# A change to a kernel

A Trainium2 kernel in raw Bass. Each change is traced through the code before it is run; then its result is given, and at the end why.

## The inputs

From the reference program:

~~~python
D_MODEL = 1024
BATCH = 1
SEQ = 512
DEPTH = 2
HGRN_HEADS = 4
HGRN_DK = D_MODEL // (2 * HGRN_HEADS)
HGRN_DV = D_MODEL // (2 * HGRN_HEADS)
RET_HEADS = 4
RET_DK = D_MODEL // (2 * RET_HEADS)
RET_DV = D_MODEL // (2 * RET_HEADS)
LIN_CHUNK = 64
EVEN_COLS = [HGRN_HEADS * HGRN_DK, HGRN_HEADS * HGRN_DK, HGRN_HEADS * HGRN_DV, HGRN_HEADS * HGRN_DV,
             RET_HEADS * RET_DK, RET_HEADS * RET_DK, RET_HEADS * RET_DV, RET_HEADS * RET_DV]
EVEN_MIX_OUT = HGRN_HEADS * HGRN_DV + RET_HEADS * RET_DV
NSA_HD = 64
NSA_HEADS = D_MODEL // NSA_HD
NSA_KV_GROUPS = 2
CMP_BLOCK = 32
CMP_STRIDE = 16
SLC_BLOCK = 64
SLC_TOPN = 16
WINDOW = 512
Q_BLOCK = 128
KVW = NSA_KV_GROUPS * NSA_HD
ODD_COLS = [NSA_HEADS * NSA_HD, KVW, KVW, KVW, KVW, KVW, KVW, 3 * NSA_HEADS]
FFN_HIDDEN = ((8 * D_MODEL // 3 + 255) // 256) * 256
N_EVEN = (DEPTH + 1) // 2
N_ODD = DEPTH // 2
RMS_EPS = 1e-6
NEG_INF = -1e30
FORCE_SCORE = 1e9
GRID_W = 64
CTX_LEN = 256
HEAD_DIM = 64
def setup_inputs(seed=0):
    out = dict(first_inputs(seed))
    for name, value in second_inputs(seed + 1).items():
        if name != "x":
            out[name + "_2"] = value
    return out
def setup_inputs(seed=0):
    import zlib
    import numpy as np
    out = dict(_drawn_inputs(seed))
    spreads = {}
    factors = {'ffn_norm': 2.9,
     'final_norm': 2.957,
     'hgrn_lower_bounds': 8.0,
     'hgrn_out_norm': 5.912,
     'ret_out_norm': 5.916,
     'cmp_pos_k': 64.0,
     'ctx_2': 4.413,
     'ada_b_2': 2.771,
     'diff_lambda_2': 8.0,
     'diff_subln_g_2': 64.0,
     'q_norm_g_2': 39.863,
     'k_norm_g_2': 34.915,
     'conv_b_2': 23.494,
     'cmp_pos_v': 7.491,
     'cmp_w1_k': 4.456,
     'cmp_w2_k': 4.784}
    for name, (base, spread) in spreads.items():
        noise = np.random.default_rng([zlib.crc32(name.encode()), seed]).standard_normal(out[name].shape)
        drawn = base * np.exp(spread * noise) if base else spread * noise
        out[name] = __import__('jax').numpy.asarray(drawn.astype(out[name].dtype))
    for name, factor in factors.items():
        out[name] = (out[name] * factor).astype(out[name].dtype)
    return out
~~~

## The kernel

This version passes the check below. Parts that the changes do not touch are left out, as marked.

~~~python
from contextlib import ExitStack
import numpy as np
import concourse.bass as bass
from concourse import mybir
F32 = mybir.dt.float32
F32R = mybir.dt.float32r
U32 = mybir.dt.uint32
ACT = mybir.ActivationFunctionType
ALU = mybir.AluOpType
AX = mybir.AxisListType
P = 128
T = 512
TT = T // P
D = 1024
KT = D // P
# ... lines 16 to 39 left out
PAIR0, PAIRS, UNITS = {}, {}, 0
for _name, _n in PLAN:
    PAIR0[_name], PAIRS[_name] = UNITS // 2, _n // 2
    UNITS += _n
LAST_PAIR = UNITS // 2 - 1
# ... lines 45 to 57 left out
def with_ada(name, first=0):
# ... lines 59 to 83 left out
    at, before = 0, {}
    for name, _ in PLAN:
        before[name] = at
        at += step(name)
    return before
HIDDEN_BEFORE = counts_before(lambda n: 8 if n[:3] == "mlp" and "up" in n or n == "conv_in"
# ... lines 90 to 101 left out
ATT_CTX = 8
# ... lines 103 to 107 left out
TURNS = [[j] if j < 16 else [16 + 2 * (j - 16), 17 + 2 * (j - 16)] for j in range(ATT_JOBS)]
# ... lines 109 to 115 left out
def program(nc, dram, out):
    with ExitStack() as ctx:
# ... lines 118 to 140 left out
        h_hi, h_lo = sb("h_hi", [P, KT, T], F32R), sb("h_lo", [P, KT, T], F32R)
# ... lines 142 to 146 left out
        w_hi = [sb(f"w_hi{s}", [P, KT, P], F32R) for s in range(2)]
        w_lo = [sb(f"w_lo{s}", [P, KT, P], F32R) for s in range(2)]
# ... lines 149 to 155 left out
        ARENA = cursor[0]
        banks = ctx.enter_context(nc.psum_tensor("banks", [P, 8, T], F32))
        psum = [banks[:, b, :] for b in range(8)]
# ... lines 159 to 168 left out
        F = overlay("ffn_", [("act", [P, 2, T]), ("hid", [P, 2, T])])
# ... lines 170 to 192 left out
        S, end = place("nsa_", ARENA, [
            ("qs", [P, NSA_HEADS, T], F32R), ("ks", [P, 2, 2, 2, T], F32R), ("tmp", [P, 2, T], F32),
            ("raw", [P, 2, T], F32), ("r2", [P, 2, 2, T], F32), ("flat", [P, 2, CMP_STRIDE, 2, NC], F32),
            ("v", [P, 2, TT, 2, NSA_D], F32), ("vz", [P, 4, 2, NSA_D], F32), ("kc", [P, 2, 2, NCP], F32R),
            ("gates", [P, TT, 48], F32), ("hid_k", [NSA_D, 2 * NC], F32), ("hid_v", [NSA_D, 2, 4, NCP], F32),
            ("cm", [P, 16], F32), ("cr", [P, 16], F32), ("nm", [P, 2, 2], F32), ("sum", [P, 2, 2], F32),
# ... lines 199 to 224 left out
        c_row = place("rows_", ARENA + 28 * 4 * T, [("c", [P, 2, D], F32)])[0]["c"]
# ... lines 226 to 232 left out
        B2 = overlay("attn_", keep)
# ... lines 234 to 242 left out
        C = overlay("conv_", [("u", [P, T + 2]), ("c", [P, T]), ("y", [P, KT, T]), ("hid", [P, 2, T])])
# ... lines 244 to 246 left out
        w_hi_done, w_lo_done = sem("w_hi_done"), sem("w_lo_done")
        unit_done = sem("unit_done")
        bank_free = [sem(f"bank_free{s}") for s in range(2)]
# ... lines 250 to 253 left out
        c_silu, c_hi, c_ready = sem("c_silu"), sem("c_hi"), sem("c_ready")
# ... lines 255 to 272 left out
        nsa_in, att_in, ctx_in, ctx_h = sem("nsa_in"), sem("att_in"), sem("ctx_in"), sem("ctx_h")
# ... lines 274 to 315 left out
        def rope_raw(kind, m):
            return {"aq": B2["aq"][:, m, :], "ak": B2["ak"][:, m, :], "bq": B2["bq"][:, m, :],
                    "bk": B3["bkt"][:]}[kind]
        token_r = aux[:, 56:60]
        def half_cols(half):
            return slice(T // 2 * half, T // 2 * half + T // 2)
# ... lines 322 to 325 left out
        def centred_before(r, half, step):
            return step * (2 * (r - 5) + half)
        def stat_half(half):
# ... lines 329 to 334 stand in the diff
            if r == 4:
                return modcol(1, k), modcol(0, k)
            return modcol(3 * r - 11, k), aux[:, 8 * r - 8 + k:8 * r - 7 + k]
        rope_cos = B3["ctx"][:].rearrange("p k t -> p (k t)").rearrange("p (b t) -> p b t", t=T)
        def rope_scale(u):
            return B2["ao"][:, u, :] if u < 4 else B2["bk"][:, 0, :]
# ... lines 341 to 344 left out
        def taken(kind, m):
            u = ATT_UNITS.index((kind, m))
            return bank_free[u % 2], PAIR0["attn_in"] + u // 2 + 1
        block = ctx.enter_context(nc.Block())
        @block.sync
        def _(sp):
# ... lines 351 to 358 left out
            with sp.Fori(1, LAST_PAIR + 1) as i:
                for s in range(2):
                    sp.wait_ge(w_lo_done, 2 * i + s - 1)
                    sp.dma_start(w_raw[s][:], dram["weights"][bass.ds(2 * i + s, 1)].rearrange(
                        "a p (k n) -> p (a k) n", n=P)).then_inc(w_loaded[s], 16)
            for half in range(2):
                for c in range(4):
                    sp.wait_ge(x_new, 4 * KT + KT * half + 2 * c + 2)
                    sp.dma_start(out[2 * c * P:(2 * c + 2) * P, half_cols(half)].rearrange("(k p) t -> p k t", p=P),
                                 x[:, 2 * c:2 * c + 2, half_cols(half)]).then_inc(out_done, 16)
            sp.wait_ge(out_done, 16 * KT)
        @block.gpsimd
        def _(pool):
# ... lines 372 to 387 left out
            def centred_sums(r, tiles=range(KT)):
# ... lines 389 to 391 left out
                for k in tiles:
                    if 0 < k < KT - 2:
                        for src, acc, done, base, _, _ in both:
                            pool.wait_ge(done, base + k + 1)
                            landed(pool.tensor_tensor(acc[:], src[:, 0, :] if k == 1 else acc[:], src[:, k, :], ALU.add))
                    if k == KT - 2:
                        for half in range(2):
                            cols = half_cols(half)
                            for src, acc, _, _, done, base in both:
                                pool.wait_ge(done, 2 * (base + half) + 1)
# ... lines 402 to 410 left out
            def nsa_side():
# ... lines 412 to 431 left out
                def head_bias(m):
                    if m == 0:
                        pool.wait_ge(vt_done, 2)
                    else:
                        pool.wait_ge(unit_done, 2 * p0 + 14)
# ... lines 437 to 513 left out
        def _(act):
# ... lines 515 to 521 left out
            def split_hi(i, s):
                act.wait_ge(w_loaded[s], 16 * i + 16)
                if not isinstance(i, int) or i > 0:
                    act.wait_ge(unit_done, 2 * i + s - 1)
                act.activation(w_hi[s][:], w_raw[s][:], ACT.Copy).then_inc(w_hi_done, 1)
            def split_hi_to(slot, i, s, done):
                act.wait_ge(w_loaded[s], 16 * i + 16)
                act.wait_ge(unit_done, done)
                act.activation(w_hi[slot][:], w_raw[s][:], ACT.Copy).then_inc(w_hi_done, 1)
            def split_next(i, s):
                if s == 0:
                    split_hi(i, 1)
                elif not isinstance(i, int) or i < LAST_PAIR:
                    split_hi(i + 1, 0)
            def load_ada(name, i, first):
                if with_ada(name, first):
                    a = i - ada_skipped(name)
                    if not isinstance(a, int) or a > 0:
                        act.wait_ge(ada_done, a)
                    act.dma_start(ada_raw[:], dram["ada"][bass.ds(a - ada_who(name)[1], 1)].rearrange("a p d -> p (a d)"))\
                       .then_inc(ada_loaded, 16)
            def silu_of_rows(rows, n):
                act.wait_ge(row_in, 16 * n)
                act.activation(rows, rows, ACT.Silu).then_inc(c_silu, 1)
            def pairs(name, body, first=0, count=None):
                p0 = PAIR0[name] + first
                p1 = PAIR0[name] + PAIRS[name] if count is None else p0 + count
                if p0 == 0:
                    for s in range(2):
                        split_next(0, s)
                        body(0, s, s)
                    p0 = 1
                tail = p1 - 1 == LAST_PAIR
                with act.Fori(p0, p1 - tail) as i:
                    for s in range(2):
                        split_next(i, s)
                        if s == 0:
                            load_ada(name, i, first)
                        body(i, s, 2 * (i - PAIR0[name]) + s)
                if tail:
                    for s in range(2):
                        split_next(LAST_PAIR, s)
                        body(LAST_PAIR, s, 2 * (LAST_PAIR - PAIR0[name]) + s)
            def pairs_ahead(name, body, first=0, count=None, table=False):
                p0 = PAIR0[name] + first
                p1 = PAIR0[name] + PAIRS[name] if count is None else p0 + count
# ... lines 568 to 588 left out
                def body(i, s, m):
                    if r > 4:
                        act.wait_ge(xc_done, 6 * (r - 5) + m + 1)
                    else:
                        act.wait_ge(bank_free[s], i + 1)
                    act.activation(N["sq"][:, bass.ds(m, 1), :], (N["xc"] if r > 4 else x)[:, bass.ds(m, 1), :],
                                   ACT.Square).then_inc(sq_done, 1)
                return body
            def scaled_squares(r, gain):
                def body(i, s, m):
                    act.wait_ge(bank_free[s], i + 1)
                    xm = x[:, bass.ds(m, 1), :]
                    act.activation(h_hi[:, bass.ds(m, 1), :], xm, ACT.Copy,
                                   scale=vec[:, bass.ds(VEC[gain] + m, 1)]).then_inc(y_hi, 1)
                    act.activation(N["sq"][:, bass.ds(m, 1), :], xm, ACT.Square).then_inc(sq_done, 1)
# ... lines 604 to 615 left out
            def load_nsa_tables():
                act.wait_ge(unit_done, 2 * PAIR0["nsa_in"])
# ... lines 618 to 638 left out
            def head_squares(n):
                o, osq, _ = head(n)
                act.wait_ge(o_sum, n + 1)
                act.activation(o, psum[2 + n % 4], ACT.Copy).then_inc(o_sq, 1)
# ... lines 643 to 649 left out
            def head_high(n):
                act.wait_ge(o_done, n + 1)
                act.activation(g_hi[:, n, :], A["o"][:, n % 2, :], ACT.Copy).then_inc(o_hi, 1)
            def first_high(k):
                act.wait_ge(x_in[k // 2], 16)
                act.activation(h_hi[:, k, :], x[:, k, :], ACT.Copy, scale=v("mix0", k)).then_inc(y_hi, 1)
# ... lines 656 to 687 left out
            for u in range(1, MIX_UNITS):
# ... lines 689 to 725 left out
                if u == 31:
                    head_squares(7)
                    act.dma_start(c_row[:], dram["c_rows"].rearrange("p (n d) -> p n d", d=D)).then_inc(row_in, 16)
# ... lines 729 to 753 left out
            def ffn(layer, groups, after=None):
                for g, w in enumerate(groups):
                    name = f"ffn{layer}_up{g}"
                    def gate(i, s, m, base=HIDDEN_BEFORE[name]):
                        if s == 0:
                            act.wait_ge(bank_free[0], i + 1)
                            act.activation(F["act"][:, 0, :], F["act"][:, 1, :], ACT.Silu).then_inc(gate_act, 1)
                        else:
                            h = i - PAIR0[name]
                            act.wait_ge(hid_done, base + h + 1)
# ... lines 764 to 776 left out
            act.activation(S5["gw_hi"][:], S4["gw"][:], ACT.Copy).then_inc(gw_hi, 1)
            def keys_high(b):
                act.wait_ge(bank_free[b], p0 + 3)
                for g in range(2):
                    for half in range(2):
                        act.activation(S["ks"][64 * half:64 * half + 64, b, 0, g, :],
                                       S["tmp"][64 * g:64 * g + 64, b, :], ACT.Copy).then_inc(k_hi, 1)
            def queries_high(m):
                act.wait_ge(bank_free[m % 2], p0 + 4 + m // 2)
                for half in range(2):
                    rows = slice(64 * half, 64 * half + 64)
                    act.activation(S["qs"][rows, 2 * m + half, :], S["tmp"][rows, m % 2, :], ACT.Copy).then_inc(q_hi, 1)
# ... lines 789 to 795 left out
            for u in range(2, 14):
# ... lines 797 to 813 left out
                if u == 7:
                    act.wait_ge(cmp_out, 1)
                    act.activation(S["kc"][:, 0, :, 0:NC], psum[6][:, 0:2 * NC].rearrange("p (g n) -> p g n", g=2),
                                   ACT.Copy).then_inc(kc_hi, 1)
# ... lines 818 to 827 left out
            for j in range(NSA_JOBS + 2):
# ... lines 829 to 836 left out
                if j > 1:
                    i = j - 2
                    W = P * ((i // 2) % TT + 1)
                    for b in range(2):
# ... lines 841 to 843 left out
                        act.activation(turned_probs(i)[:, b, 0:W], psum[6 + b][:, 0:W], ACT.Copy).then_inc(n_tk, 1)
# ... lines 845 to 853 left out
                if j > 1:
# ... lines 855 to 857 left out
                    if i % 8 == 2 and i > 8:
                        m = i // 8 - 1
                        act.wait_ge(n_o, 8 * (m + 1))
                        act.activation(g_hi[:, m, :], psum[m % 2], ACT.Copy).then_inc(n_hi, 1)
            act.wait_ge(n_o, NSA_JOBS)
            act.activation(g_hi[:, 7, :], psum[1], ACT.Copy).then_inc(n_hi, 1)
            def load_row():
                act.dma_start(c_row[:, 0, :], dram["c_rows"][:, 0:D]).then_inc(row_in, 16)
# ... lines 866 to 879 left out
            def close_halves(name, r, body):
                i = PAIR0[name] + PAIRS[name] - 1
                more = i < LAST_PAIR
                def square(half, s):
                    cols = half_cols(half)
# ... lines 885 to 901 left out
                def chunk(half, c):
                    cols, two = half_cols(half), slice(2 * c, 2 * c + 2)
# ... lines 904 to 913 left out
                    if more:
                        act.wait_ge(h_mod, halves_before(r, half, KT) + 2 * c + 2)
                        act.activation(h_hi[:, two, cols], N["sq"][:, two, cols], ACT.Copy).then_inc(y_hi, 1)
                m = 2 * (PAIRS[name] - 2)
                split_hi(i - 1, 1)
                split_hi(i, 0)
                body(i - 1, 0, m)
                split_hi_to(2, i, 1, 2 * i - 1)
                if more:
                    split_hi_to(1, i + 1, 0, 2 * i)
                body(i - 1, 1, m + 1)
                if more:
                    split_hi_to(3, i + 1, 1, 2 * i)
# ... lines 927 to 929 left out
                if more:
                    split_hi_to(0, i + 2, 0, 2 * i + 1)
                square(1, 0)
                if more:
# ... lines 934 to 936 left out
                if not more:
                    chunk(0, 0)
                chunk(0, 1)
                if more:
                    chunk(0, 2)
                root_half(1)
                if not more:
# ... lines 944 to 962 stand in the diff
                               scale=ln_cols[:, bass.ds(24 + m, 1)]).then_inc(x_new, 1)
            p0 = PAIR0["attn_in"]
            settle_first(p0, 0, 0)
            settle_first(p0, 1, 1)
            act.wait_ge(unit_done, 2 * p0)
            for k in range(KT):
                act.wait_ge(ctx_h, k + 1)
                act.activation(g_hi[:, k, 0:CTX], B3["ctx"][:, k, :], ACT.Copy).then_inc(c_hi, 1)
# ... lines 971 to 986 left out
            def copy_keys(n):
                g, half = n // 2, n % 2
                act.wait_ge(rope_done, len(ROPE_TILES))
# ... lines 990 to 997 stand in the diff
                if 5 <= u < 10:
                    square_rows(u - 5)
                if u == 6:
                    act.wait_ge(lam_sum, 1)
                    act.activation(B2["lam"][:, 0:2], psum[7][:, 0:2], ACT.Exp).then_inc(lam_exp, 1)
# ... lines 1003 to 1010 left out
            def exponentials(j, b):
                act.wait_ge(a_max, 2 * j + b + 1)
                e = B4["e"][:, j % 3, b, :]
                act.activation(e, e, ACT.Exp, bias=B2["nm"][:, j % 2, b:b + 1], scale=-1.0,
                               accum_out=B2["sum"][:, j % 2, b:b + 1]).then_inc(a_exp, 1)
            def copy_lot(t):
# ... lines 1017 to 1021 left out
                act.activation(probs(t), turned, ACT.Copy).then_inc(a_tk, 1)
                if O_READY_AT.get(t) is not None:
# ... lines 1024 to 1026 left out
                    act.activation(dst, psum[u % 2], ACT.Copy).then_inc(a_hi, 1)
# ... lines 1028 to 1053 left out
            def head_high(h):
                act.wait_ge(f_o, h + 1)
                act.activation(g_hi[:, h, :], B4["o"][:, h % 2, :], ACT.Copy).then_inc(f_hi, 1)
# ... lines 1057 to 1059 left out
            act.activation(g_hi[:, 7, :], psum[1], ACT.Copy).then_inc(a_hi, 1)
# ... lines 1061 to 1065 left out
            head_high(3)
            load_row()
            last_product("out2", 5)
# ... lines 1069 to 1092 stand in the diff
                        pairs(f"mlp{layer}_down{g}", nothing)
# ... lines 1094 to 1103 stand in the diff
                k = m - 16
# ... lines 1105 to 1111 stand in the diff
            mlp(1)
        @block.vector
        def _(dve):
# ... lines 1115 to 1119 left out
            def split_lo(i, s):
                dve.wait_ge(w_hi_done, 2 * i + s + 1)
                dve.tensor_tensor(w_lo[s][:], w_raw[s][:], w_hi[s][:].bitcast(F32), ALU.subtract)\
                   .then_inc(w_lo_done, 1)
            def split_lo_to(slot, i, s):
                dve.wait_ge(w_hi_done, 2 * i + s + 1)
                dve.tensor_tensor(w_lo[slot][:], w_raw[s][:], w_hi[slot][:].bitcast(F32), ALU.subtract)\
                   .then_inc(w_lo_done, 1)
            def split_next(i, s):
                if s == 0:
                    split_lo(i, 1)
                elif not isinstance(i, int) or i < LAST_PAIR:
                    split_lo(i + 1, 0)
            def take_ada(name, i, first):
                if with_ada(name, first):
                    a = i - ada_skipped(name)
                    who, skipped = ada_who(name)
                    if not isinstance(a, int) or a > 0:
                        dve.wait_ge(ada_taken, a)
                    dve.wait_ge(ada_loaded, 16 * a + 16)
                    dve.tensor_tensor_reduce(ada_raw[:], ada_raw[:], c_row[:, who, :], 1.0, 0.0, ALU.mult, ALU.add,
                                             ada_col[:]).then_inc(ada_done, 1)
                    dve.wait_ge(ada_done, a + 1)
                    dve.tensor_scalar(mod[:, bass.ds(a - skipped, 1), who], ada_col[:],
                                      vec[:, bass.ds(VEC["ada_b"] + a - skipped, 1)], None, ALU.add)\
                       .then_inc(ada_taken, 1)
            def pairs(name, body, first=0, count=None):
                p0 = PAIR0[name] + first
                p1 = PAIR0[name] + PAIRS[name] if count is None else p0 + count
                if p0 == 0:
                    for s in range(2):
                        split_next(0, s)
                        body(0, s, s)
                    p0 = 1
                tail = p1 - 1 == LAST_PAIR
                with dve.Fori(p0, p1 - tail) as i:
                    for s in range(2):
                        split_next(i, s)
                        if s:
                            take_ada(name, i, first)
                        body(i, s, 2 * (i - PAIR0[name]) + s)
                if tail:
                    for s in range(2):
                        split_next(LAST_PAIR, s)
                        body(LAST_PAIR, s, 2 * (LAST_PAIR - PAIR0[name]) + s)
# ... lines 1165 to 1178 left out
            def add_residual(i, s, m):
                dve.wait_ge(unit_done, 2 * i + s + 1)
# ... lines 1181 to 1189 left out
                def body(i, s, m):
                    add_residual(i, s, m)
                    scaled_low(r, gain, m)
                return body
            def split_between(name, r, gain, first):
                p0, p1 = PAIR0[name] + first, PAIR0[name] + PAIRS[name]
# ... lines 1196 to 1282 left out
            def evict(u):
                bank, s = psum[mix_bank(u)], u % 2
                dve.wait_ge(unit_done, u + 1)
# ... lines 1286 to 1451 left out
            dve.wait_ge(c_silu, 1)
# ... lines 1453 to 1456 left out
            def ffn(layer, groups, after=None):
                for g, w in enumerate(groups):
                    name = f"ffn{layer}_up{g}"
                    def hidden(i, s, m, base=HIDDEN_BEFORE[name]):
                        h = i - PAIR0[name]
                        dve.wait_ge(unit_done, 2 * i + s + 1)
                        if s == 0:
                            dve.tensor_tensor(F["act"][:, 1, :], psum[0], row_scale, ALU.mult).then_inc(bank_free[0], 1)
                            dve.wait_ge(gate_act, base + h + 1)
                            dve.tensor_tensor(F["act"][:, 0, :], F["act"][:, 0, :], row_scale, ALU.mult)\
                               .then_inc(up_scaled, 1)
                        else:
                            dve.wait_ge(up_scaled, base + h + 1)
                            dve.tensor_tensor(F["hid"][:, 0, :], F["act"][:, 0, :], psum[1], ALU.mult)\
                               .then_inc(hid_done, 1)
                            dve.wait_ge(hid_hi, base + h + 1)
                            dve.tensor_tensor(g_lo[:, bass.ds(h, 1), :], row(F["hid"][:, 0, :]),
                                              g_hi[:, bass.ds(h, 1), :].bitcast(F32), ALU.subtract)\
                               .then_inc(bank_free[1], 1)
# ... lines 1476 to 1484 left out
            def take_value(i, s, m):
                dve.wait_ge(unit_done, 2 * i + s + 1)
                dve.tensor_tensor(S["raw"][:, s, :], psum[s], row_scale, ALU.mult).then_inc(bank_free[s], 1)
            def take_blocks(kv):
                dve.wait_ge(unit_done, 2 * p0 + 3 + kv)
# ... lines 1490 to 1496 left out
            def take_keys(b):
                dve.wait_ge(unit_done, 2 * p0 + 5 + b)
# ... lines 1499 to 1508 left out
            def take_scaled(m):
                s = m % 2
                dve.wait_ge(unit_done, 2 * p0 + 7 + m)
# ... lines 1512 to 1585 left out
            def low_out(m, ready, bank):
                dve.wait_ge(ready, m + 1)
                dve.tensor_tensor(g_lo[:, m, :], bank, g_hi[:, m, :].bitcast(F32), ALU.subtract).then_inc(g_ready, 1)
# ... lines 1589 to 1633 left out
            dve.wait_ge(c_silu, 2)
# ... lines 1635 to 1660 left out
            def gated_residual(name, part, r=None):
                def body(i, s, m):
                    dve.wait_ge(unit_done, 2 * i + s + 1)
                    xm = x[:, bass.ds(m, 1), :]
                    dve.scalar_tensor_tensor(xm, row(psum[s]), mod[:, bass.ds(8 * part + m, 1), 0], xm,
                                             ALU.mult, ALU.add).then_inc(bank_free[s], 1)
                    if r:
                        dve.wait_ge(bank_free[s], i + 1)
                        dve.wait_ge(shift_done, r - 4)
                        dve.scalar_tensor_tensor(N["xc"][:, bass.ds(m, 1), :], row(psum[3]), -1.0 / P, xm,
                                                 ALU.mult, ALU.add).then_inc(xc_done, 1)
# ... lines 1672 to 1677 left out
            def close_halves(name, part, r, body):
                i = PAIR0[name] + PAIRS[name] - 1
                more = i < LAST_PAIR
                def take(half, s):
                    cols, m = half_cols(half), 6 + s
# ... lines 1683 to 1692 left out
                    else:
                        dve.wait_ge(unit_done, 2 * i + s + 1)
# ... lines 1695 to 1705 left out
                def close(half):
                    cols, last = half_cols(half), KT - 1
# ... lines 1708 to 1745 left out
                def normal(half, c):
                    if c == 0:
                        dve.wait_ge(scale_done, half_count(r, half))
                    cols, two = half_cols(half), slice(2 * c, 2 * c + 2)
# ... lines 1750 to 1762 left out
                if more:
                    split_lo_to(1, i + 1, 0)
                take(0, 0)
                if more:
                    split_lo_to(3, i + 1, 1)
# ... lines 1768 to 1783 left out
                scale(1)
                for c in range(4):
                    centre(1, c)
# ... lines 1787 to 1796 stand in the diff
            for k in range(KT):
                dve.tensor_scalar(B3["ctx"][:, k, :], B3["ctx"][:, k, :], modcol(1, k, 1), modcol(0, k, 1),
                                  ALU.mult, ALU.add).then_inc(ctx_h, 1)
# ... lines 1800 to 1804 left out
            dve.memset(B2["lam"][:, 2:4], 0.0).then_inc(lam_prod, 1)
            dve.wait_ge(lam_prod, 1)
            dve.tensor_tensor(B2["lam"][0:64, 2:4], lam[:, :, 0], lam[:, :, 1], ALU.mult).then_inc(lam_prod, 1)
            def take_unit(u):
                kind, m = ATT_UNITS[u]
# ... lines 1810 to 1816 stand in the diff
                    dst = {"ak": B2["ak"][:, m, :], "av": B3["avt"][:, m, :], "bk": B3["bkt"][:], "bv": B3["bvt"][:]}[kind]
                    dve.tensor_copy(dst[:, 0:CTX], psum[2 + s][:, 0:CTX])
                    dve.tensor_copy(dst[:, CTX:NK], psum[s]).then_inc(bank_free[s], 1)
            lc = B2["lam"]
# ... lines 1821 to 1849 left out
            def copy_values(n):
                dve.wait_ge(vt_done, 2 + n + 1)
                dst = B2["bv"][:] if n == 0 else B2["av"][:, :, (n - 1) * P:n * P]
                dve.tensor_copy(dst, two_banks(V_BANK[n]).rearrange("p (k n) -> p k n", n=P)).then_inc(vt_copied, 1)
            p0 = PAIR0["attn_in"]
# ... lines 1855 to 1861 stand in the diff
                if u == 8:
                    lambda_columns()
                if u in (12, 16, 17):
# ... lines 1865 to 1876 left out
            for j in range(ATT_JOBS + 1):
                if j < ATT_JOBS:
# ... lines 1879 to 1882 left out
                    for b in range(2):
                        dve.wait_ge(a_s, 2 * j + b + 1)
                        sums = banks[:, 2 + 2 * b:4 + 2 * b, :].rearrange("p a t -> p (a t)")[:, 0:NK]
                        dve.tensor_tensor_reduce(B4["e"][:, j % 3, b, :], sums, zeros, -1.0, 3.0e38, ALU.add, ALU.min,
                                                 B2["nm"][:, j % 2, b:b + 1]).then_inc(a_max, 1)
# ... lines 1888 to 1910 left out
            def scaled_head(h):
                dve.wait_ge(f_root, h + 1)
                if h > 1:
                    dve.wait_ge(g_ready, G_BEFORE["attn_in"] + 4 + h - 1)
                dve.scalar_tensor_tensor(B4["o"][:, h % 2, :], B2["ao"][:, h, :], lc[:, 2:3], B4["rstd"][:, h, :],
# ... lines 1916 to 1929 left out
            def mlp(layer):
                for g in range(4):
                    name = f"mlp{layer}_up{g}"
                    def hidden(i, s, m, base=HIDDEN_BEFORE[name]):
                        dve.wait_ge(bank_free[s], i + 1)
                        dve.tensor_tensor(F["hid"][:, s, :], F["act"][:, s, :], F["act"][:, s, :], ALU.mult)\
                           .then_inc(hid_done, 1)
                        dve.wait_ge(hid_done, base + m + 1)
                        dve.wait_ge(hid_hi, base + m + 1)
                        dve.tensor_tensor(g_lo[:, bass.ds(m, 1), :], row(F["hid"][:, s, :]),
# ... lines 1940 to 1954 stand in the diff
                    if layer and g == 0:
                        dve.wait_ge(ada_taken, ADA_JOBS)
                    gated_residual(f"mlp{layer}_down{g}", 6 * layer + 5, 6 + 2 * layer if g == 3 else None)
            gated_residual("out2", 2, 5)
            mlp(0)
            dve.wait_ge(h_ready, 7 * KT)
            landed(dve.memset(C["u"][:, 0:1], 0.0))
            landed(dve.memset(C["u"][:, T + 1:T + 2], 0.0))
            def convolve(i, s, m):
                if s == 1:
                    k = i - PAIR0["conv_in"]
                    dve.wait_ge(bank_free[0], i + 1)
                    dve.wait_ge(unit_done, 2 * i + 2)
                    dve.tensor_tensor(C["u"][:, 1:T + 1], C["c"][:], psum[1], ALU.mult).then_inc(bank_free[1], 1)
                    dve.wait_ge(bank_free[1], i + 1)
                    y = C["y"][:, bass.ds(k, 1), :]
                    for n in range(3):
                        u = row(C["u"][:, n:n + T])
# ... lines 1973 to 1979 left out
            def gated(i, s, m):
                k = m - 16
                dve.wait_ge(unit_done, 2 * i + s + 1)
                dve.tensor_tensor(row(C["hid"][:, s, :]), C["y"][:, bass.ds(k, 1), :], row(psum[s]), ALU.mult)\
                   .then_inc(hid_done, 1)
                dve.wait_ge(hid_hi, HIDDEN_BEFORE["conv_in"] + k + 1)
                dve.tensor_tensor(g_lo[:, bass.ds(k, 1), :], row(C["hid"][:, s, :]),
                                  g_hi[:, bass.ds(k, 1), :].bitcast(F32), ALU.subtract).then_inc(g_ready, 1)
# ... lines 1988 to 1994 stand in the diff
            gated_residual("out3", 8, 7)
# ... lines 1996 to 2002 stand in the diff
                for bank, hi, lo in moving:
                    for n, k in enumerate(fresh[2][:kts] if fresh else range(kts)):
                        if fresh:
                            pe.wait_ge(fresh[0], fresh[1] + n + 1)
# ... lines 2007 to 2013 stand in the diff
            def token_shift(p0):
                pe.wait_ge(bank_free[0], p0 + 1)
                pe.matmul(psum[3], ones, x[:, 0, :], start=True, stop=True).then_inc(shift_done, 1)
            def pairs(name, hi, lo, kts=KT, first=0, count=None, fresh=None, r=None):
                p0 = PAIR0[name] + first
                p1 = PAIR0[name] + PAIRS[name] if count is None else p0 + count
                if fresh:
                    unit(p0, 0, [(psum[0], hi, lo)], kts, fresh)
                    unit(p0, 1, [(psum[1], hi, lo)], kts, inside=(2, lambda: token_shift(PAIR0[name])) if r and r > 4 else None)
                    p0 += 1
                with pe.Fori(p0, p1 - 1 if r else p1) as i:
                    unit(i, 0, [(psum[0], hi, lo)], kts)
                    unit(i, 1, [(psum[1], hi, lo)], kts)
                if r:
                    close_halves(name, r, hi, lo, kts)
            def token_sums(acc, first):
                for t in range(TT):
                    mm = pe.matmul(psum[2][:, first + t:first + t + 1], acc[:, t * P:(t + 1) * P], ones[:, 0:1],
# ... lines 2032 to 2040 left out
            def half_steps(bank, slot, half, hi, lo, steps, kts=KT):
                cols = half_cols(half)
# ... lines 2043 to 2047 left out
            def sum_half(r, half):
                bank, cols = stat_half(half), half_cols(half)
# ... lines 2050 to 2066 left out
            def close_halves(name, r, hi, lo, kts):
                i = PAIR0[name] + PAIRS[name] - 1
                for s in range(2):
                    pe.wait_ge(w_lo_done, 2 * i + s + 1)
                    pe.wait_ge(bank_free[s], i)
                    half_steps(psum[s], 2 * s, 0, hi, lo, range(kts), kts).then_inc(unit_half, 1)
                half_steps(psum[6], 0, 1, hi, lo, range(6 if kts == KT else 5), kts)
                sum_half(r, 0)
                half_steps(psum[6], 0, 1, hi, lo, range(6 if kts == KT else 5, kts), kts).then_inc(unit_done, 1)
                half_steps(psum[7], 2, 1, hi, lo, range(kts // 2), kts)
                spread_half(r, 0)
                half_steps(psum[7], 2, 1, hi, lo, range(kts // 2, kts), kts).then_inc(unit_done, 1)
# ... lines 2079 to 2081 left out
            def open_halves(name, r):
                p0 = PAIR0[name]
                def first_steps(half):
                    at = 4 * KT + halves_before(r, half, 4)
                    pe.wait_ge(y_hi, at + 1)
                    for s in range(2):
                        if half == 0:
                            pe.wait_ge(w_lo_done, 2 * p0 + s + 1)
                        for k in range(2):
                            for w in (w_hi, w_lo):
                                pe.matmul(psum[s][:, half_cols(half)], w[1 + 2 * s][:, k, :], h_hi[:, k, half_cols(half)],
                                          start=(k == 0 and w is w_hi), stop=False)
                    pe.wait_ge(h_ready, at + 1)
                    for s in range(2):
                        for k in range(2):
                            pe.matmul(psum[s][:, half_cols(half)], w_hi[1 + 2 * s][:, k, :], h_lo[:, k, half_cols(half)],
                                      start=False, stop=False)
                def steps(half, s, c):
                    pe.wait_ge(h_ready, 4 * KT + halves_before(r, half, 4) + c + 1)
# ... lines 2101 to 2120 stand in the diff
                square_means(r)
                unit(p0, 1, [(psum[1], h_hi, h_lo)], inside=(5, lambda: spread_scales(r)))
            def mix_unit(u):
                s, bank = u % 2, psum[mix_bank(u)]
                pe.wait_ge(w_lo_done, u + 1)
                if u > 3:
                    pe.wait_ge(bank_free[s], u // 2)
                for k in range(KT):
# ... lines 2129 to 2136 left out
                    for a, (w, m) in enumerate(((w_hi, h_hi), (w_hi, h_lo), (w_lo, h_hi))):
                        mm = pe.matmul(bank, w[s][:, k, :], m[:, k, :], start=(k == 0 and a == 0),
                                       stop=(k == KT - 1 and a == 2))
                mm.then_inc(unit_done, 1)
# ... lines 2141 to 2148 left out
            def level_grams(e):
# ... lines 2150 to 2157 left out
                def cols(t, n=1):
# ... lines 2159 to 2236 left out
            for k, s in [(k, s) for part in (range(4), range(4, KT - 1), (KT - 1,)) for s in range(2) for k in part]:
                if k == 0:
                    pe.wait_ge(w_lo_done, 2 * p0 + s + 1)
# ... lines 2240 to 2244 left out
                if k == KT - 1:
                    mm.then_inc(unit_done, 1)
# ... lines 2247 to 2414 left out
                                               turned_probs(i + half)[:, b, t * P:(t + 1) * P], start=False, stop=last)
                                if last:
                                    mm.then_inc(n_o, 1)
# ... lines 2418 to 2428 stand in the diff
                kind, m = NORM_TILES[u]
                w = rope_raw(kind, m).shape[1]
# ... lines 2431 to 2440 left out
            def turn_values_of_unit(n):
# ... lines 2442 to 2444 left out
                    pe.wait_ge(vt_copied, 2 + (1 if n == 2 else n))
                src = B3["avt"][:, n - 1, :] if n else B3["bvt"][:]
# ... lines 2447 to 2456 stand in the diff
                if 6 <= u < 11:
                    square_sums(u - 6)
                if u in (11, 15, 16, 17):
# ... lines 2460 to 2485 left out
            def add_two_lots(t):
# ... lines 2487 to 2490 left out
                if t in (32, 40):
                    pe.wait_ge(g_ready, G_BEFORE["attn_in"] + u - 5)
# ... lines 2493 to 2506 left out
            for j in range(ATT_JOBS + 2):
# ... lines 2508 to 2513 left out
                if j < ATT_JOBS:
                    qi = j % 4
                    m = j // 4 if j < 16 else (j - 16) // 4
                    for b in range(2):
# ... lines 2518 to 2520 left out
                        q = B2["aq" if j < 16 else "bq"][rows, m, qi * P:(qi + 1) * P]
                        keys = B2["ak"][rows, m, :] if j < 16 else B2["bk"][rows, m // 2, :]
# ... lines 2523 to 2525 left out
                if j > 1:
                    first = TURNS[j - 2][0]
                    if j == ATT_JOBS + 1:
                        head_sums(2)
                    turn_lot(j - 2, first)
                    if 0 < first < 17:
                        add_lot(first - 1)
                    elif first:
                        add_two_lots(first - 2)
# ... lines 2535 to 2539 left out
                    if first > 15:
                        turn_lot(j - 2, first + 1)
            add_two_lots(N_TURNS - 2)
            pairs("out2", g_hi, g_lo, fresh=(g_ready, G_BEFORE["attn_in"], (4, 5, 6, 7, 0, 1, 2, 3)), r=5)
            def mlp(layer):
# ... lines 2545 to 2556 stand in the diff
    k, n = a.shape
    pad = (-k) % D
# ... lines 2559 to 2568 left out
def lay_out(w):
# ... lines 2570 to 2575 left out
    for layer in range(2):
        gate_up, down = tiles(w["ffn_w_gate_up"][layer]), w["ffn_w_down"][layer]
        h0, half = 0, gate_up.shape[0] // 2
        for g, n in enumerate(FFN_GROUPS):
            u[f"ffn{layer}_up{g}"] = np.stack([gate_up[h0:h0 + n], gate_up[half + h0:half + h0 + n]], 1)\
# ... lines 2581 to 2587 left out
    for layer in range(2):
# ... lines 2589 to 2623 left out
    half = (i[:, None] // 64 == i[None, :] // 64)
# ... lines 2625 to 2661 left out
~~~

## The check

Each version is built for the chip and then run in the instruction-level simulator with its race detector on. The run must end, and the outputs must be finite and agree with the reference within bounds. A version can fail by a data race, a semaphore race, a deadlock, NaN or inf, wrong values, a read of memory that it has not written, or a refusal by the build. The simulator fills memory that was never written with NaN and refuses most reads of bytes that still belong to an earlier tile.

## Change 1, to the kernel above

~~~diff
--- before.py
+++ after.py
@@ -329,6 +329,7 @@
             return psum[2 + 4 * half]
         def mean_half(half):
             return psum[4 + 3 * half]
+        third_bank = psum[5]
         def modcol(part, k, who=0):
             return mod[:, 8 * part + k, who:who + 1]
         def modulation(r, k):
@@ -944,19 +945,27 @@
                     chunk(0, 2)
                 for half, c in ((0, 3), (1, 0), (1, 1), (1, 2), (1, 3)):
                     chunk(half, c)
+                if more:
+                    split_hi_to(2, i + 2, 1, 2 * i + 2)
             def settle(r, k):
                 j = 8 * (r - 5) + k
                 act.activation(x[:, bass.ds(k, 1), :], N["y"][:, bass.ds(k, 1), :], ACT.Identity,
                                scale=ln_cols[:, bass.ds(j, 1)], bias=aux[:, bass.ds(j, 1)]).then_inc(x_new, 1)
             def and_settle(r, body):
-                def settled(i, s, m):
-                    body(i, s, m)
+                def settled(i, s, m, bank=None):
+                    body(i, s, m, bank)
                     settle(r, m)
                 return settled
             def open_halves(name, body):
                 p0 = PAIR0[name]
                 body(p0, 0, 0)
                 body(p0, 1, 1)
+                load_ada(name, p0 + 1, 1)
+                split_hi(p0 + 2, 0)
+                body(p0 + 1, 0, 2, third_bank)
+                if name == "mlp0_up0":
+                    silu_of_rows(c_row[:, 0, :], 3)
+                body(p0 + 1, 1, 3)
             last_product("ffn1_down2", 4)
             def settle_first(i, s, m):
                 act.activation(x[:, bass.ds(m, 1), :], N["xc"][:, bass.ds(m, 1), :], ACT.Copy,
@@ -990,8 +999,9 @@
                 act.activation(B2["bk"][64 * half:64 * half + 64, g, :], B3["bkt"][64 * g:64 * g + 64, :], ACT.Copy)\
                    .then_inc(bk_copied, 1)
             for u in range(2, 18):
-                split_next(p0 + u // 2, u % 2)
-                if u == 2:
+                if u > 2:
+                    split_next(p0 + u // 2, u % 2)
+                if u == 4:
                     act.dma_start(B3["rope"][:], dram["rope_tab"].rearrange("p (c t) -> p c t", c=2)).then_inc(att_in, 16)
                 if u < 8:
                     settle_first(p0, 0, u)
@@ -1069,24 +1079,18 @@
             def mlp(layer):
                 for g in range(4):
                     name = f"mlp{layer}_up{g}"
-                    def hidden(i, s, m, base=HIDDEN_BEFORE[name]):
+                    def hidden(i, s, m, bank=None, base=HIDDEN_BEFORE[name]):
                         act.wait_ge(unit_done, 2 * i + s + 1)
                         act.wait_ge(hid_done, base + m - 1)
                         act.wait_ge(hid_hi, base + m - 1)
-                        act.activation(F["act"][:, s, :], psum[s], ACT.Relu).then_inc(bank_free[s], 1)
+                        act.activation(F["act"][:, s, :], psum[s] if bank is None else bank, ACT.Relu)\
+                           .then_inc(bank_free[s], 1)
                         act.wait_ge(bank_free[s], i + 1)
                         act.activation(g_hi[:, bass.ds(m, 1), :], row(F["act"][:, s, :]), ACT.Square).then_inc(hid_hi, 1)
                     if g == 0:
                         body = and_settle(5 + 2 * layer, hidden)
                         open_halves(name, body)
-                        if layer == 0:
-                            p1 = PAIR0[name] + 1
-                            split_next(p1, 0)
-                            body(p1, 0, 2)
-                            split_next(p1, 1)
-                            silu_of_rows(c_row[:, 0, :], 3)
-                            body(p1, 1, 3)
-                        pairs(name, body, 2 - layer)
+                        pairs(name, body, 2)
                     else:
                         pairs(name, hidden)
                     if g < 3:
@@ -1094,10 +1098,10 @@
                     else:
                         last_product(f"mlp{layer}_down{g}", 6 + 2 * layer)
             mlp(0)
-            def take_c(i, s, m):
+            def take_c(i, s, m, bank=None):
                 if s == 0:
                     act.wait_ge(unit_done, 2 * i + 1)
-                    act.activation(C["c"][:], psum[0], ACT.Copy).then_inc(bank_free[0], 1)
+                    act.activation(C["c"][:], psum[0] if bank is None else bank, ACT.Copy).then_inc(bank_free[0], 1)
                 else:
                     act.wait_ge(bank_free[1], i + 1)
             def gated(i, s, m):
@@ -1105,7 +1109,7 @@
                 act.wait_ge(hid_done, HIDDEN_BEFORE["conv_in"] + k + 1)
                 act.activation(g_hi[:, bass.ds(k, 1), :], row(C["hid"][:, s, :]), ACT.Copy).then_inc(hid_hi, 1)
             open_halves("conv_in", and_settle(6, take_c))
-            pairs("conv_in", and_settle(6, take_c), 1, 3)
+            pairs("conv_in", and_settle(6, take_c), 2, 2)
             pairs("conv_in", take_c, 4, 4)
             pairs("conv_in", gated, 8, 4)
             last_product("out3", 7)
@@ -1787,10 +1791,17 @@
                     normal(1, c)
                 if more:
                     split_lo_to(0, i + 2, 0)
+                    split_lo_to(2, i + 2, 1)
             def open_halves(name, body):
                 p0 = PAIR0[name]
                 body(p0, 0, 0)
                 body(p0, 1, 1)
+                split_lo(p0 + 2, 0)
+                body(p0 + 1, 0, 2)
+                if name == "mlp0_up0":
+                    dve.wait_ge(c_silu, 3)
+                take_ada(name, p0 + 1, 1)
+                body(p0 + 1, 1, 3)
             pairs("ffn1_down2", add_residual, 0, 2)
             close_halves("ffn1_down2", None, 4, add_residual)
             dve.wait_ge(ctx_in, 16)
@@ -1810,7 +1821,8 @@
                 i, s = p0 + u // 2, u % 2
                 dve.wait_ge(unit_done, 2 * i + s + 1)
                 if kind == "aq":
-                    dve.tensor_scalar(B2["aq"][:, m, :], psum[s], 0.125, None, ALU.mult).then_inc(bank_free[s], 1)
+                    dve.tensor_scalar(B2["aq"][:, m, :], third_bank if u == 2 else psum[s], 0.125, None, ALU.mult)\
+                       .then_inc(bank_free[s], 1)
                 elif kind == "bq":
                     dve.tensor_copy(B2["bq"][:, m, :], psum[s]).then_inc(bank_free[s], 1)
                 else:
@@ -1855,7 +1867,8 @@
             take_unit(0)
             take_unit(1)
             for u in range(2, 18):
-                split_next(p0 + u // 2, u % 2)
+                if u > 2:
+                    split_next(p0 + u // 2, u % 2)
                 if u in (2, 3):
                     for k in range(4 * u - 8, 4 * u - 4):
                         ctx_low(k)
@@ -1940,15 +1953,7 @@
                                           g_hi[:, bass.ds(m, 1), :].bitcast(F32), ALU.subtract).then_inc(hid_lo, 1)
                     if g == 0:
                         open_halves(name, hidden)
-                    if layer == 0 and g == 0:
-                        p1 = PAIR0[name] + 1
-                        for s in range(2):
-                            split_next(p1, s)
-                            hidden(p1, s, 2 + s)
-                        dve.wait_ge(c_silu, 3)
-                        pairs(name, hidden, 2)
-                    else:
-                        pairs(name, hidden, 1 if g == 0 else 0)
+                    pairs(name, hidden, 2 if g == 0 else 0)
                     if layer == 0 and g == 3:
                         dve.wait_ge(ada_taken, ADA_JOB0["mlp0_down3"])
                         modulations((7,), (1,))
@@ -1988,7 +1993,7 @@
                 dve.wait_ge(g_ready, G_BEFORE["conv_in"] + k + 1)
                 dve.sem_inc(bank_free[s], 1)
             open_halves("conv_in", convolve)
-            pairs("conv_in", convolve, 1, 7)
+            pairs("conv_in", convolve, 2, 6)
             pairs("conv_in", gated, 8, 4)
             dve.wait_ge(ada_taken, ADA_JOB0["mlp1_up0"])
             modulations((10,), (2,))
@@ -1996,7 +2001,8 @@
             mlp(1)
         @block.tensor
         def _(pe):
-            def unit(i, s, moving, kts=KT, fresh=None, inside=None):
+            def unit(i, s, moving, kts=KT, fresh=None, inside=None, slot=None):
+                slot = s if slot is None else slot
                 pe.wait_ge(w_lo_done, 2 * i + s + 1)
                 if not isinstance(i, int) or i > 0:
                     pe.wait_ge(bank_free[s], i)
@@ -2007,7 +2013,7 @@
                         if inside and n == inside[0]:
                             inside[1]()
                         for a, (w, m) in enumerate(((w_hi, hi), (w_hi, lo), (w_lo, hi))):
-                            mm = pe.matmul(bank, w[s][:, k, :], m[:, k, :], start=(n == 0 and a == 0),
+                            mm = pe.matmul(bank, w[slot][:, k, :], m[:, k, :], start=(n == 0 and a == 0),
                                            stop=(n == kts - 1 and a == 2))
                 mm.then_inc(unit_done, 1)
             IN_ORDER = tuple(range(KT))
@@ -2101,20 +2107,40 @@
                     mm = half_steps(psum[s], 1 + 2 * s, half, h_hi, h_lo, (2 * c, 2 * c + 1))
                     if half == 1 and c == 3:
                         mm.then_inc(unit_done, 1)
+                def third_high(half, c):
+                    cols = half_cols(half)
+                    for k in (2 * c, 2 * c + 1):
+                        for m in (h_hi, h_lo):
+                            pe.matmul(third_bank[:, cols], w_hi[0][:, k, :], m[:, k, cols],
+                                      start=(half == 0 and k == 0 and m is h_hi), stop=False)
+                def third_low():
+                    pe.wait_ge(w_lo_done, 2 * (p0 + 1) + 1)
+                    for k in range(KT):
+                        mm = pe.matmul(third_bank, w_lo[0][:, k, :], h_hi[:, k, :], start=False, stop=(k == KT - 1))
+                    mm.then_inc(unit_done, 1)
                 for s in range(2):
                     pe.wait_ge(bank_free[s], p0)
                 first_steps(0)
                 sum_half(r, 1)
                 steps(0, 0, 1)
                 steps(0, 1, 1)
+                pe.wait_ge(w_hi_done, 2 * (p0 + 1) + 1)
+                third_high(0, 0)
+                third_high(0, 1)
                 spread_half(r, 1)
                 for c in (2, 3):
                     for s in range(2):
                         steps(0, s, c)
+                    third_high(0, c)
                 first_steps(1)
+                third_high(1, 0)
                 for c in (1, 2, 3):
                     for s in range(2):
                         steps(1, s, c)
+                    third_high(1, c)
+                third_low()
+                if name != "attn_in":
+                    unit(p0 + 1, 1, [(psum[1], h_hi, h_lo)], slot=2)
             def open_stage(name, r):
                 p0 = PAIR0[name]
                 unit(p0, 0, [(psum[0], h_hi, h_lo)], fresh=(h_ready, KT * r, IN_ORDER))
@@ -2418,11 +2444,11 @@
             pairs("out1", g_hi, g_lo, fresh=(g_ready, G_BEFORE["nsa_in"], IN_ORDER))
             ffn(1, FFN_GROUPS)
             ctx_hi, ctx_lo = g_hi[:, :, 0:CTX], g_lo[:, :, 0:CTX]
-            def attn_unit(i, s, with_ctx):
+            def attn_unit(i, s, with_ctx, slot=None):
                 moving = [(psum[s], h_hi, h_lo)]
                 if with_ctx:
                     moving.append((psum[2 + s][:, 0:CTX], ctx_hi, ctx_lo))
-                unit(i, s, moving)
+                unit(i, s, moving, slot=slot)
             p0 = PAIR0["attn_in"]
             open_halves("attn_in", 4)
             def square_sums(u):
@@ -2447,10 +2473,10 @@
                 for t in range(KEY_TILES):
                     mm = pe.transpose(two_banks(V_BANK[n])[:, t * P:(t + 1) * P], src[:, t * P:(t + 1) * P], ident)
                 mm.then_inc(vt_done, 1)
-            for u in range(2, 18):
+            for u in range(3, 18):
                 if u == ATT_CTX:
                     pe.wait_ge(c_ready, KT)
-                attn_unit(p0 + u // 2, u % 2, u >= ATT_CTX)
+                attn_unit(p0 + u // 2, u % 2, u >= ATT_CTX, 2 if u == 3 else None)
                 if u == 5:
                     pe.wait_ge(lam_prod, 2)
                     pe.matmul(psum[7][:, 0:2], ones, B2["lam"][:, 2:4], start=True, stop=True).then_inc(lam_sum, 1)
@@ -2545,12 +2571,12 @@
                 for g in range(4):
                     if g == 0:
                         open_halves(f"mlp{layer}_up{g}", 5 + 2 * layer)
-                    pairs(f"mlp{layer}_up{g}", h_hi, h_lo, first=1 if g == 0 else 0)
+                    pairs(f"mlp{layer}_up{g}", h_hi, h_lo, first=2 if g == 0 else 0)
                     pairs(f"mlp{layer}_down{g}", g_hi, g_lo, fresh=(hid_lo, 8 * (4 * layer + g), IN_ORDER),
                           r=6 + 2 * layer if g == 3 else None)
             mlp(0)
             open_halves("conv_in", 6)
-            pairs("conv_in", h_hi, h_lo, first=1)
+            pairs("conv_in", h_hi, h_lo, first=2)
             pairs("out3", g_hi, g_lo, fresh=(g_ready, G_BEFORE["conv_in"], IN_ORDER), r=7)
             mlp(1)
 def tiles(a, n_in=None):
~~~

### Trace

1. Hunks in order.
 - `third_bank = psum[5]` is named.
 - ACT `close_halves` gains `split_hi_to(2, i + 2, 1, 2 * i + 2)`. `settled` passes `bank`. ACT `open_halves` takes over pair p0+1 (`load_ada`, `split_hi(p0 + 2, 0)`, two bodies, the silu).
 - ACT attention loop skips `split_next` at u=2 and issues the rope DMA at u=4.
 - ACT `hidden` and `take_c` accept a bank. Pair ranges start at 2.
 - DVE gains `split_lo_to(2, i + 2, 1)`, the matching `open_halves`, a `third_bank` read for u=2 and shorter pair ranges.
 - PE `unit` gains `slot`. `open_halves` gains `third_high`, `third_low` and a slot-2 unit. The attention loop starts at u=3.

2. Slot 2, with i the last pair of the closing product and p0 = i+1. Does the new hi split overwrite weights still in use? Slot 2 held unit (i,1), read by `half_steps(psum[1], 2, ...)` and `half_steps(psum[7], 2, ...)`. The latter ends with the second `.then_inc(unit_done, 1)`, making the count 2i+2. The new split waits for exactly 2i+2. PE completes matmuls in program order, so both reads are over. `split_lo_to(2, ...)` waits `w_hi_done >= 2(i+2)+2`, which that ACT instruction signals, so w_lo[2] is covered transitively.

3. Counter order. ACT splits run (i+1,1), (i+2,0), (i+2,1), then (p0+2,0) in `open_halves`, then (p0+2,1) from `split_next(p0+2, 0)`. Since i+2 = p0+1, no unit is missing or repeated. DVE matches: slot 0, slot 2, `split_lo(p0+2, 0)`, then `split_lo(p0+2, 1)`. In attention, the skipped u=2 would have been (p0+1,1). u=3 gives (p0+2,0), u=4 gives (p0+2,1).

4. Can the weight loads stall? The load for (p0+1,1) waits `w_lo_done >= 2(p0+1)+1-1 = 2p0+2`, met by `split_lo_to(3, i + 1, 1)`. The load for (p0+2,0) waits 2p0+3, met by `split_lo_to(0, i + 2, 0)`. Both precede their users, so the loads do not form a cycle.

5. Slot 0 around the third unit. `third_high` reads w_hi[0] after `w_hi_done >= 2p0+3`, which is split (p0+1,0). `third_low` waits `w_lo_done >= 2p0+3`, signalled at the end of DVE `close_halves` without needing the third unit. The next writer, `split_hi(p0+2, 0)`, waits `unit_done >= 2(p0+2)-1 = 2p0+3`. The first two units give 2p0+1 and 2p0+2, and `third_low` gives 2p0+3. The slot is therefore free, and `split_lo(p0+2, 0)` follows through `w_hi_done`.

6. PSUM written bits in bank 5. Only (half 0, k 0, h_hi) has start set. The Trainium skill's PSUM page says the first matmul clears the bits of the whole 2 KiB bank, and later unflagged matmuls overwrite clear bits. Half 1's first write to columns 256–511 therefore overwrites, and the next ones add. `third_low` then spans 512 columns, all bits set, and adds. The calls are (0,0),(0,1),(0,2),(0,3),(1,0),(1,1),(1,2),(1,3): every k in both halves, with hi·hi, hi·lo and lo·hi all present. An fp32 tile of 512 columns is one bank, a legal output.

7. Are h tiles ready? (0,0) follows `first_steps(0)`, which waits `h_ready` for its first pair. (0,1) follows `steps(0, 0, 1)`. In the loops `third_high(half, c)` follows `steps(half, s, c)`. (1,0) follows `first_steps(1)`. Each read is preceded by its wait on the same queue.

8. Does something else occupy bank 5? `stat_half` is banks 2 and 6, `mean_half` 4 and 7, shift 3, halves 0, 1, 6, 7. `spread_half`'s body is left out; `spread_half(r, 1)` runs between third parts, and no printed line puts it in bank 5. Attention's earlier scores in banks 4–5 are read by DVE before it performs the out2 work on which PE waits.

9. Release of bank 5. In the mlp and conv stages the body reads `bank` and increments bank_free[0]. PE's `unit(p0+2, 0)` waits `bank_free[0] >= p0+2`. In attention `take_unit(2)` increments it and PE u=4 waits the same value. Later PE use of bank 5 is ordered. Is unit 2 of kind "aq"? `ATT_UNITS` is left out, but `square_rows(u-5)` for u=5..9 fits normed tiles at units 4–8, after four "aq" units.

10. The slot-2 unit. `unit(p0+1, 1, slot=2)` waits `w_lo_done >= 2p0+4` and `bank_free[1] >= p0+1`. Body (p0,1) releases that, needing only unit_done 2p0+2. The same holds for attention u=3. Slot 1, rewritten by `split_hi(p0+2, 1)`, waits 2p0+4, well after pair p0's reads.

11. ACT against DVE in mlp. For m=2 ACT waits `hid_done >= base+1`, supplied by DVE body (p0,0). For m=3 it is base+2. DVE's `split_lo(p0+2, 0)` needs ACT's split, which precedes ACT's third body. `wait_ge(c_silu, 3)` precedes `take_ada`, and ACT's silu follows its third body without needing DVE's fourth. No loop of waits forms.

12. Conv. `take_c` for pair p0+1 writes C["c"] after `bank_free[1] >= p0+1`, DVE's signal that pair p0 consumed it. ACT settles m=0..3, then `2, 2` gives m=4..7; DVE `2, 6` covers pairs 2..7; all twelve conv pairs remain covered. The signature order `(i, s, m, bank, base)` agrees with `body(i, s, m, bank)`.

13. Ada jobs. ACT and DVE both use `(name, p0 + 1, 1)`. For conv and mlp1 this replaces the trip formerly made with first=1. `with_ada` is left out, so the treatment of "mlp0_up0" at first=1 is not visible; that its argument exists for the old first=2 start suggests the trip is skipped there. Both engines agree either way.

14. Rope DMA at u=4 is later on the same ACT queue, behind a stronger unit_done wait (2p0+4). The left-out readers use `att_in`; no printed consumer holds back PE's u=3.

15. Forecast: a pass. The riskiest access is the third unit's accumulation in bank 5; the single start with disjoint halves closes its arithmetic, and `bank_free[0] >= p0+2` its reuse. Residual doubt lies in unseen `spread_half` and `with_ada`.

Verdict before the run: it passes the check (chance of passing: 80 in 100).

### Result

The version passed the check. It also gave the right result on a Trainium2 chip.

## Why change 1 passed

A near version failed with a data race:

~~~text
RaceCondition: Single-core race (core 0)
WRITE(attn1_rope_144) without proper synchronization with prior op READ(more_w_hi3_127) which is PE instruction #6112, but this WRITE is only synchronized with PE instructions through #6069. The current op is SDMA packets on HWDGE queue of Activation (qActDynamicHW) engines 0,1,2,3,4,5,6,7,8,9,10,11,12,13,14,15 (#88 on engine 0).
Prior Instruction I-14606 :  PE Matmult out=[dt.float32@banks_set+768:[[4096, 128], [1, 256]]] in=[dt.float32r@h_lo_51_set+256:[[4096, 128], [1, 256]], dt.float32r@more_w_hi3_127_set:[[1024, 128], [1, 128]]] start_tensor_calc=False stop_tensor_calc=False tile_size=(128, 128) tile_position=(0, 0) 
[cut]
~~~

From that version to this one:

~~~diff
--- before.py
+++ after.py
@@ -1002,5 +1002,5 @@
                 if u > 2:
                     split_next(p0 + u // 2, u % 2)
-                if u == 2:
+                if u == 4:
                     act.dma_start(B3["rope"][:], dram["rope_tab"].rearrange("p (c t) -> p c t", c=2)).then_inc(att_in, 16)
                 if u < 8:
~~~

The place closest to breaking is the rope load into `B3["rope"]`, whose bytes are shared with the fourth weight slot. The near version's message names that pair: the write of `attn1_rope_144` against the read of `more_w_hi3_127`. The matmul's output offset 768 is bank 1 from column 256. The weight operand has no offset in its slot, so k is 0. That fits the `h_lo` matmul of `first_steps(1)`, which reads `w_hi[1 + 2 * s][:, k, :]` with s = 1, in the second half of unit (p0,1).

In the earlier kernel the load at u = 2 followed `split_next(p0 + 1, 0)`, which is `split_hi(p0+1, 1)` with `act.wait_ge(unit_done, 2 * i + s - 1)` at 2p0+2. That count comes from the last matmul of unit (p0,1), so the reads were over. `if u > 2:` removes that split and its wait. The nearest printed unit wait left ahead of u = 2 is `act.wait_ge(unit_done, 2 * p0)`, which asks nothing of unit (p0,1). The message's sync reaches past that count, since more than 43 matmuls lie between it and the reported read; the waits on `ctx_h`, which DVE raises after its `close_halves`, may account for that. It still stops at #6069, short of #6112.

With `if u == 4:` the ACT queue first passes `split_hi(p0+2, 0)` at 2p0+3 and `split_hi(p0+2, 1)` at 2p0+4. The DMA issues behind both. The rule comes from the code and the message: a wait that protected another instruction left with the deleted split. The shared address is known only from the message, since the placement lines are left out.

The trace in hindsight. The forecast was right. Step 14 carried the deciding fact: the load sits "behind a stronger unit_done wait (2p0+4)". It never said that the wait protects w_hi[3], nor that u = 2 had lost its 2p0+2 wait. The recount holds for 2i+2, 2p0+2, 2p0+3, 2p0+4, the eight third-part calls and the hidden waits base+1 and base+2. Step 9's unit kind and step 13's ada skip were guesses from left-out lines. Step 8 could not see `spread_half`. The passing run on the simulator and chip shows no failure from any of these, though it does not print their values.

To carry over. When a split or load is taken out of a loop trip, list the semaphore waits it carried and check which later instruction on that queue, such as a DMA into overlaid memory, relied on them.
